# A change to a kernel

A Trainium2 kernel in raw Bass. Each change is traced through the code before it is run; then its result is given, and at the end why.

## The inputs

From the reference program:

~~~python
D_MODEL = 1024
BATCH = 1
SEQ = 512
DEPTH = 2
N_EVEN = (DEPTH + 1) // 2
N_ODD = DEPTH // 2
MIX_WIDTH = D_MODEL
HALF = MIX_WIDTH // 2
ML_HEADS = 4
ML_HD = HALF // ML_HEADS
ML_CHUNK = 64
FOX_HEADS = 8
FOX_HD = HALF // FOX_HEADS
FOX_QBLOCK = 128
SSM_HEADDIM = 64
SSM_HEADS = HALF // SSM_HEADDIM
SSM_GROUPS = 2
SSM_HPG = SSM_HEADS // SSM_GROUPS
SSM_STATE = 128
SSM_CONV = 4
SSM_CHUNK = 128
SSM_CONV_CH = HALF + 2 * SSM_GROUPS * SSM_STATE
POOL_WINDOWS = (2, 4, 8, 16)
POOL_GROUPS = 4
POOL_GW = HALF // POOL_GROUPS
D_FF = 256 * ((8 * D_MODEL // 3 + 255) // 256)
FFN_CONV = 3
EVEN_IN = 4 * HALF + 2 * ML_HEADS + 3 * HALF + FOX_HEADS
ODD_IN = HALF + SSM_CONV_CH + SSM_HEADS + HALF
LN_EPS = 1e-5
ALPHA = (2.0 * DEPTH) ** 0.25
BETA = (8.0 * DEPTH) ** -0.25
DEPTH_2 = 1
GDN_HEADS = 8
GDN_DK = 128
GDN_DV = 128
GDN_CONV = 4
GDN_CHUNK = 64
DSA_HEADS = 8
DSA_KV_HEADS = 2
DSA_DH = 128
IDX_HEADS = 8
IDX_DIM = 64
TOPK_MAX = 256
Q_BLOCK = 128
D_FF_2 = 2816
def setup_inputs(seed=0):
    out = dict(first_inputs(seed))
    for name, value in second_inputs(seed + 1).items():
        if name != "x":
            out[name + "_2"] = value
    return out
def setup_inputs(seed=0):
    import zlib
    import numpy as np
    out = dict(_drawn_inputs(seed))
    spreads = {}
    factors = {'ev_ml_norm': 8.0,
     'od_conv_b': 5.307,
     'od_d_skip': 7.016,
     'od_ssm_norm': 6.774,
     'od_pool_b': 6.859,
     'ffn_conv_b': 4.346,
     'norm1_g_2': 3.493,
     'gdn_norm_g_2': 7.94,
     'idx_k_norm_g_2': 6.529,
     'branch_gate_b_2': 8.0,
     'norm2_g_2': 11.831,
     'ffn_conv_b_2': 11.519,
     'final_g_2': 8.267}
    for name, (base, spread) in spreads.items():
        noise = np.random.default_rng([zlib.crc32(name.encode()), seed]).standard_normal(out[name].shape)
        drawn = base * np.exp(spread * noise) if base else spread * noise
        out[name] = __import__('jax').numpy.asarray(drawn.astype(out[name].dtype))
    for name, factor in factors.items():
        out[name] = (out[name] * factor).astype(out[name].dtype)
    return out
~~~

## The kernel

This version passes the check below. Parts that the changes do not touch are left out, as marked.

~~~python
from contextlib import ExitStack
import numpy as np
import concourse.bass as bass
from concourse import mybir
ALU = mybir.AluOpType
ACT = mybir.ActivationFunctionType
F32 = mybir.dt.float32
BF16 = mybir.dt.bfloat16
F32R = mybir.dt.float32r
AX_X = mybir.AxisListType.X
P = 128
SEQ = 512
TILES = SEQ // P
# ... lines 14 to 18 left out
DEPTH = 2
ALPHA = (2.0 * DEPTH) ** 0.25
# ... lines 21 to 24 left out
TOPK = min(256, SEQ // 4)
# ... lines 26 to 30 left out
POOL_WINDOWS = (2, 4, 8, 16)
BLOCK = 32
XBC_AT = (0, 1, 2, 3, 4, 6, 5, 7)
RUNS = [
    ("small0", 1), ("mq", 4), ("mk", 4), ("mv", 4), ("fv", 4), ("fq", 4), ("fk", 4), ("mo", 4), ("out0", 8),
    ("up0", 2 * FC), ("down0", FC),
    ("small1", 1), ("pool", 4), ("xbc", 8), ("z1", 4), ("out1", 8),
    ("up1", 2 * FC), ("down1", FC),
# ... lines 39 to 42 left out
FIRST, _u = {}, 0
for _name, _n in RUNS:
    FIRST[_name] = _u
# ... lines 46 to 67 left out
    def next(self, *key):
        self.n += 1
        if key:
            self.marks[key] = self.n
        return 1
    def mark(self, *key):
        self.marks[key] = self.n
    def find(self, *key):
        return self.marks.get(key, 1)
def build_program(nc, stream, params, brow, poolw, consts, xt, xn, gains, out, marks):
    with ExitStack() as ctx:
# ... lines 79 to 82 left out
        arena = sb("arena", [P, 62, SEQ])
# ... lines 84 to 87 left out
        with nc.sbuf_tensor("scratch", [P, 16, SEQ], F32) as scratch:
            pass
        xs = sb("xs", [P, 16, SEQ], F32R)
# ... lines 91 to 96 left out
        ones = sb("ones", [P, SEQ])
# ... lines 98 to 100 left out
        bank = [ctx.enter_context(nc.psum_tensor(f"bank{b}", [P, SEQ], F32)) for b in range(8)]
# ... lines 102 to 112 left out
        XT, XN, OUT = by_token(0), by_token(24), by_token(24)
        GB = by_token(20, 2)
# ... lines 115 to 118 left out
        xn_sem, gb_sem = sem("tokens_loaded"), sem("gains_loaded")
        units_done, whi_done, wlo_done = sem("units_done"), sem("weights_high_done"), sem("weights_low_done")
        tensor_out, scalar_out, vector_out, gpsimd_out = sem("tensor_out"), sem("scalar_out"), sem("vector_out"), sem("gpsimd_out")
        tensor_at, scalar_at, vector_at, gpsimd_at = (Counts(marks.setdefault(n, {})) for n in ("tensor", "scalar", "vector", "gpsimd"))
        SCALAR, VECTOR = (scalar_out, scalar_at), (vector_out, vector_at)
        out_sem = sem("out_sem")
        x_sem = [sem(f"input_loaded{q}") for q in range(4)]
        nloads = 2
# ... lines 127 to 133 stand in the diff
            sp.dma_start(ring[:, 0, :], stream[0]).then_inc(ring_sem[0], 16)
            for q in range(4):
                sp.dma_start(U[:, 2 * q:2 * q + 2, :], xt[:, 2 * q:2 * q + 2, :]).then_inc(x_sem[q], 16)
            sp.dma_start(par[:], params).then_inc(par_sem, 16)
            for s in (1, 2, 3):
                sp.dma_start(ring[:, s, :], stream[s]).then_inc(ring_sem[s], 16)
            sp.dma_start(con[:], consts).then_inc(in_sem, 16)
            sp.dma_start(arena[:, 20:22, :], brow.rearrange("a (c n) -> a c n", c=2).to_broadcast([P, 2, SEQ])).then_inc(in_sem, 16)
# ... lines 142 to 144 left out
            for u in range(SLOTS, UNITS):
                if u == FIRST["out0"]:
                    sp.wait_ge(tensor_out, tensor_at.find("ml", "den", ML_HEADS - 1))
                    sp.dma_start(XT, xn).then_inc(xn_sem, 16)
                if u in gains_at:
                    n, semaphore, at, key = gains_at[u]
                    sp.wait_ge(semaphore, at.find(*key))
                    sp.dma_start(GB, gains[n:n + 1].to_broadcast([P, 2, DM])).then_inc(gb_sem, 16)
# ... lines 153 to 174 left out
        pbuf = [arena[:, 44 + 2 * g:46 + 2 * g, :].rearrange("p a n -> p (a n)") for g in range(6)]
# ... lines 176 to 221 left out
        parts_space = {layer: [arena[:, c, :].bitcast(BF16) for c in chunks] for layer, chunks in ((0, (12, 13, 14)), (1, (61, 19, 55)), (2, (54, 55)))}
        def spread_rows(layer, h):
            return parts_space[layer][0][0:72, h * P:(h + 1) * P]
        def parts(layer, which):
            return parts_space[layer][1 + which // 2][:, which % 2 * SEQ:(which % 2 + 1) * SEQ]
# ... lines 227 to 229 left out
        def ml_weights(n):
            return arena[:, n % 3, 0:SEQ - ml_order[n][1] * P]
        def ml_sums(h):
            return arena[:, 6 + h % 2, :]
        def ml_p(n):
            h, j = ml_order[n]
            return ml_sums(h) if j == 0 else arena[:, 3 + n % 3, 0:SEQ - j * P]
# ... lines 237 to 242 left out
        mo_pieces = {MO_FIRST + MO_STEP * j + x: [(("mo", j), k) for k in ks] for j in range(4) for x, ks in enumerate(((0, 1), (2,), (3,), (4, 5), (6,), (7,)))}
# ... lines 244 to 246 left out
        ssm_steps = [dict(h=h, j=j, sel=spread_rows(1, h), rows=parts(1, j)[0:72, j * P:], bias=small[:, 32 + j * 8 + h:33 + j * 8 + h], k=xbc[:, 4 + h // 4, j * P:(j + 1) * P],
                          q=xbc[:, 6 + h // 4, j * P:], v=xpad[:, j, h, :], num=h // 2 % 2, first=j == 0 and h % 2 == 0,
                          kept=arena[:, (50 if h < 4 else 12) + j, 0:SEQ - j * P], fresh=h % 4 == 0, at=(h // 4, j),
# ... lines 250 to 252 left out
        def ssm_weights(n):
            return arena[:, 44 + n % 3, 0:SEQ - ssm_steps[n]["j"] * P]
        def ssm_p(n):
            return arena[:, 47 + n % 3, 0:SEQ - ssm_steps[n]["j"] * P]
# ... lines 257 to 259 left out
        z_pieces = {Z_STEP * j + x: [(j, k) for k in ks] for j in range(4) for x, ks in enumerate(((0, 1), (2,), (3,), (4,), (5,), (6,), (7,)))}
# ... lines 261 to 263 left out
        fox_steps = [dict(w=(i + 1) * P, q=fq[:, h // 2, i * P:(i + 1) * P], k=fk[:, h, 0:(i + 1) * P],
                          more=[(spread_rows(0, h), parts(0, 1)[0:72, 0:(i + 1) * P], 0, (i + 1) * P), (idb[:], mqb[:], i * P, (i + 1) * P)],
                          v=[fv[:, j, h, :] for j in range(i + 1)], ob=c % 2, oc=i * P, start=h % 2 == 0, stop=h % 2 == 1,
                          claim=i == 0 and h % 2 == 0, last=i == TILES - 1 and h % 2 == 1, o=c, dst=4 + c)
                     for c in range(4) for i in range(TILES) for h in (2 * c, 2 * c + 1)]
        dsa_steps = [dict(w=(i + 1) * P, q=dq[:, h, i * P:(i + 1) * P], k=dk[:, h // 4, 0:(i + 1) * P],
                          more=[(idb[:], madd[:, i, 0:(i + 1) * P] if i else mqb[:], 0, (i + 1) * P)],
                          v=[dv[:, j, (h // 4) * P:(h // 4 + 1) * P] for j in range(i + 1)], ob=h % 2, oc=i * P, start=True, stop=True,
                          claim=i == 0, last=i == TILES - 1, o=h, dst=h)
                     for h in range(DSA_HEADS) for i in range(TILES)]
        for steps, work in ((fox_steps, arena[:, 24:31, :]), (dsa_steps, arena[:, 48:55, :])):
            for n, st in enumerate(steps):
                st["ps"], st["ts"] = work[:, n % 4, :], work[:, 4 + n % 3, :]
        @block.tensor
        def _(pe):
# ... lines 279 to 290 left out
            def run_units(name, prog, operand=None, after=None, j0=0, middle=None):
                for j in range(j0, COUNT[name]):
# ... lines 293 to 304 left out
                    reader[b] = (prog, ("read", name, j))
# ... lines 306 to 331 left out
            def token_parts(name, slot, ready):
                n, u0 = COUNT[name], FIRST[name]
                waited, claimed, done = set(), set(), {}
                def part(j, tt, half):
                    if (j, tt, half) in done:
                        return done[j, tt, half]
                    if j not in waited:
                        waited.add(j)
                        unit_split(u0 + j)
                    if (j, tt) not in waited:
                        waited.add((j, tt))
# ... lines 343 to 376 left out
            def turn(name, tt):
                src = XN if name[:3] == "rms" else XT
                pe.wait_ge(vector_out, vector_at.find("normed", name, tt))
                for g in range(2):
                    for c in range(4 * g, 4 * g + 4):
                        m = nc.tensor.transpose(bank[2 * tt + g][:, (c % 4) * P:(c % 4 + 1) * P], src[:, tt, c * P:(c + 1) * P], ident)
                    m.then_inc(tensor_out, tensor_at.next("turned", name, tt, g))
# ... lines 384 to 403 left out
            def ssd():
                for n in range(SSM_SLOTS):
                    if n < len(ssm_steps):
# ... lines 407 to 413 left out
                        m.then_inc(tensor_out, tensor_at.next("ssd", "e", n))
                        reader[b] = (SCALAR, ("ssd", "w", n))
                        if st["fresh"]:
# ... lines 417 to 422 left out
                            m.then_inc(tensor_out, tensor_at.next("ssd", "s", n))
# ... lines 424 to 426 left out
                    if n >= 2:
# ... lines 428 to 431 left out
                        pe.wait_ge(vector_out, vector_at.find("ssd", "p", k))
                        m = nc.tensor.matmul(bank[st["num"]][:, st["j"] * P:], st["v"], ssm_p(k), start=st["first"], stop=st["last"])
                        m.then_inc(tensor_out, tensor_at.next("ssd", "pv", k))
# ... lines 435 to 474 left out
            def attention(name, steps, between=None):
                N = len(steps)
                for n in range(N + 3):
                    if n < N:
# ... lines 479 to 481 left out
                        if name == "fox" and n % 8 == 0:
                            pe.wait_ge(vector_out, vector_at.find("read", "fq", n // 8))
# ... lines 484 to 508 left out
                        m.then_inc(tensor_out, tensor_at.next(name, "pv", k))
# ... lines 510 to 644 left out
                token_products("out1", out1_part, "ln1_1", head=4, tiles=((0, 1, 3), (2,)))
# ... lines 646 to 831 left out
        def _(act):
            A = nc.scalar.activation
            split = [0]
            def split_units(end):
                for v in range(split[0], min(end, UNITS - 1) + 1):
                    act.wait_ge(ring_sem[v % SLOTS], 16 * (v // SLOTS + 1))
                    A(whi[:, v % SLOTS, :], ring[:, v % SLOTS, :], ACT.Copy).then_inc(whi_done, 1)
                split[0] = max(split[0], end + 1)
# ... lines 840 to 867 left out
            def token_norm(name, nxt, eps, gain, bias=None, first=None):
                split_units(FIRST[name] + COUNT[name] + 1)
                source = 14 if bias is None else 13
                for tt in range(TILES):
                    if first is not None:
                        act.wait_ge(vector_out, vector_at.find("variance", first[0], tt))
                        A(stats(tt, 16, 17), stats(tt, 13, 14), ACT.Sqrt, bias=epsilon(first[1])).then_inc(scalar_out, scalar_at.next("root", first[0], tt))
                    act.wait_ge(vector_out, vector_at.find("variance", nxt, tt))
                    A(stats(tt, 15, 16), stats(tt, source, source + 1), ACT.Sqrt, bias=epsilon(eps)).then_inc(scalar_out, scalar_at.next("root", nxt, tt))
                    if gain is None:
                        continue
                    for g in range(2):
                        act.wait_ge(tensor_out, tensor_at.find("turned", nxt, tt, g))
                        for c in range(4 * g, 4 * g + 4):
                            A(U[:, c, tt * P:(tt + 1) * P], bank[2 * tt + g][:, (c % 4) * P:(c % 4 + 1) * P], ACT.Identity, scale=col(gain, c),
                              bias=0.0 if bias is None else col(bias, c)).then_inc(scalar_out, scalar_at.next("x32", nxt, tt, g))
                        act.wait_ge(scalar_out, scalar_at.n)
                        A(xhi[:, 4 * g:4 * g + 4, tt * P:(tt + 1) * P], U[:, 4 * g:4 * g + 4, tt * P:(tt + 1) * P], ACT.Copy).then_inc(scalar_out, scalar_at.next("xh", nxt, tt, g))
# ... lines 886 to 899 left out
                            act.wait_ge(tensor_out, tensor_at.find(name, "pv", k - 3))
# ... lines 901 to 903 left out
                        act.wait_ge(tensor_out, tensor_at.find(name, "pv", n - 3))
# ... lines 905 to 907 left out
            def mlstm():
                for n in range(ML_SLOTS):
                    if n < ML_STEPS:
# ... lines 911 to 916 left out
                        A(ml_weights(n), bank[2 if n % 2 == 0 else 6][:, 0:SEQ - j * P], ACT.Exp, bias=small[:, j * 4 + h:j * 4 + h + 1]).then_inc(scalar_out, scalar_at.next("ml", "w", n))
                    head_norms(n)
                    key_unit(n)
            def key_unit(n):
# ... lines 921 to 923 left out
                if name == "fk":
# ... lines 925 to 927 left out
                    for e in range(2):
                        p0 = 64 * e
                        A(fk[p0:p0 + 64, 2 * j + e, :], bank_of("fk", j)[p0:p0 + 64, :], ACT.Identity, bias=col("b_fk", j, p0, p0 + 64)).then_inc(scalar_out, scalar_at.next("read", "fk", j))
            def head_norms(n):
# ... lines 932 to 938 left out
                if x == 0 and 0 <= h < ML_HEADS:
                    act.wait_ge(tensor_out, tensor_at.find("ml", "pv", 4 * h + 3))
# ... lines 941 to 949 left out
            def beside_fox(n):
                head_norms(ML_SLOTS + n)
                key_unit(ML_SLOTS + n)
                if n in mo_evacuate:
                    j = mo_evacuate[n]
                    act.wait_ge(units_done, FIRST["mo"] + j + 1)
                    A(gate[:, j, :], bank[7][:], ACT.Exp, bias=small[:, 32 + j:33 + j], scale=-1.0).then_inc(scalar_out, scalar_at.next("read", "mo", j))
# ... lines 957 to 971 left out
            def ssd():
                for n in range(SSM_SLOTS):
                    if n < len(ssm_steps):
                        st, W = ssm_steps[n], SEQ - ssm_steps[n]["j"] * P
                        if n == 0:
                            act.wait_ge(vector_out, vector_at.find("gate1", "cols"))
                            act.wait_ge(vector_out, vector_at.find("pooled", 3))
                        act.wait_ge(tensor_out, tensor_at.find("ssd", "e", n))
                        if n >= 3:
                            act.wait_ge(vector_out, vector_at.find("ssd", "p", n - 3))
                        A(ssm_weights(n), bank[2 + n % 2][:, 0:W], ACT.Exp, bias=st["bias"]).then_inc(scalar_out, scalar_at.next("ssd", "w", n))
                        if st["fresh"]:
                            act.wait_ge(tensor_out, tensor_at.find("ssd", "s", n))
                            A(st["kept"], bank[4 + n % 2][:, 0:W], ACT.Copy).then_inc(scalar_out, scalar_at.next("ssd", "kept", st["at"]))
# ... lines 986 to 1053 left out
            for j in range(4):
                unit_done("mk", j)
                A(mk[:, j, :], bank_of("mk", j)[:], ACT.Identity, bias=col("b_mk", j)).then_inc(scalar_out, scalar_at.next("read", "mk", j))
# ... lines 1057 to 1066 left out
            if True:
# ... lines 1068 to 1073 left out
                for j in range(8 + 1):
# ... lines 1075 to 1078 left out
                    if j >= 1:
                        at = XBC_AT[j - 1]
                        act.wait_ge(vector_out, vector_at.find("read", "xbc", j - 1))
# ... lines 1082 to 1098 left out
                token_norm("out1", "ln1_1", LN_EPS, "ln1_g1", "ln1_b1")
                scalar_at.mark("stage", "ln1_1")
                ffn(1)
                token_norm("down1", "rms1", RMS_EPS, "norm1", first=("ln2_1", LN_EPS))
# ... lines 1103 to 1109 left out
                A(row[59][0:8, :], b[32:40, :], ACT.Sigmoid).then_inc(scalar_out, scalar_at.next("read", "small2", 0))
# ... lines 1111 to 1137 left out
                def between_heads(n):
# ... lines 1139 to 1141 left out
                    if k == DC:
                        act.wait_ge(units_done, FIRST["z2b"] + j + 1)
                        A(z2[:, 4 + j, :], bank[7][:], ACT.Copy).then_inc(scalar_out, scalar_at.next("read", "z2b", j))
                attention("dsa", dsa_steps, between_heads)
                act.wait_ge(units_done, FIRST["z2b"] + COUNT["z2b"])
                A(z2[:, 7, :], bank[7][:], ACT.Copy).then_inc(scalar_out, scalar_at.next("read", "z2b", 3))
                stage_end(act, scalar_at, "dsa")
            if True:
                def gate_column(x, c, g, hh):
                    return small[:, c * 40 + 8 * x + 4 * g + hh:c * 40 + 8 * x + 4 * g + hh + 1]
                def decay(dst, b, c, g, *key):
                    for hh in range(4):
                        ng = small[:, 160 + c * 8 + 4 * g + hh:161 + c * 8 + 4 * g + hh]
                        A(dst[:, hh, :], tile(b)[:, hh, :], ACT.Exp, bias=ng).then_inc(scalar_out, scalar_at.next(*key))
                for j in range(24):
# ... lines 1157 to 1159 left out
                    if 1 <= j <= 16:
                        done = arena[:, 24 + gqkv_at[j - 1], :]
                        act.wait_ge(vector_out, vector_at.find("read", "gqkv", j - 1))
# ... lines 1163 to 1183 left out
                for j in range(DC):
# ... lines 1185 to 1188 left out
                    A(gate_high[:, j % 2, :], bank_of("gatea", j)[:], ACT.Tanh, bias=small[:, 216 + j:217 + j], scale=0.5).then_inc(scalar_out, scalar_at.next("read", "gatea", j))
                    A(z2[:, j, :], z2[:, j, :], ACT.Silu).then_inc(scalar_out, scalar_at.next("z2", j))
                    act.wait_ge(vector_out, vector_at.find("read", "gqkv", 16 + j))
# ... lines 1192 to 1236 left out
                token_norm("out2", "rms2", RMS_EPS, "norm2")
                scalar_at.mark("stage", "rms2")
            ffn(2)
            token_norm("down2", "rmsf", RMS_EPS, None)
        @block.gpsimd
        def _(pool):
# ... lines 1243 to 1248 left out
            def residual(n, name):
                pool.wait_ge(gb_sem, 16 * (n + 1))
                pool.wait_ge(tensor_out, tensor_at.find("turned", name, TILES - 1, 1))
                for tt in range(TILES):
                    for i, op in enumerate((ALU.mult, ALU.add)):
                        for half in (0, 1):
                            h = slice(half * SEQ, (half + 1) * SEQ)
                            if i:
                                pool.wait_ge(gpsimd_out, gpsimd_at.find("gained", name, tt, half))
                            nc.gpsimd.tensor_tensor(XT[:, tt, h], XT[:, tt, h], GB[:, i, h], op).then_inc(gpsimd_out, gpsimd_at.next("gained" if i == 0 else "shifted", name, tt, half))
                gpsimd_at.mark("res", name)
            residual(0, "ln1_0")
            gpsimd_at.mark("stage", "ln2_0")
            pool.wait_ge(tensor_out, tensor_at.find("stage", "ln2_0"))
            pool.wait_ge(scalar_out, scalar_at.find("stage", "ln2_0"))
# ... lines 1264 to 1281 stand in the diff
            pool.wait_ge(tensor_out, tensor_at.find("stage", "rms1"))
            pool.wait_ge(scalar_out, scalar_at.find("stage", "rms1"))
            pool.wait_ge(vector_out, vector_at.find("stage", "rms1"))
            nc.gpsimd.memset(ikp, 0.0).then_inc(gpsimd_out, gpsimd_at.next("pads2"))
            gpsimd_at.mark("stage", "topk")
            gpsimd_at.mark("stage", "dsa")
            pool.wait_ge(units_done, FIRST["gatea"] + COUNT["gatea"])
            for G in gdn_work:
# ... lines 1290 to 1293 left out
            for c, g, part in gdn_order:
                t, G = (c, g), gdn_work[g]
                if part == 0:
# ... lines 1297 to 1303 left out
                    for dst, b, x in (("t5", 0, 0), ("t5", 2, 1), ("t6", 0, 0), ("t6", 1, 1)):
                        q = slice(b * BLOCK, (b + 1) * BLOCK)
                        nc.gpsimd.tensor_copy(G[dst][q, :, BLOCK * x:BLOCK * (x + 1)], lower_diag[q, m, :]).then_inc(gpsimd_out, gpsimd_at.next("placed", t))
# ... lines 1307 to 1314 left out
                elif part == 9 and c < TILES - 1:
                    cs = slice(c * P, (c + 1) * P)
                    pool.wait_ge(vector_out, vector_at.find("scaled", t))
                    nc.gpsimd.tensor_tensor(MIX[:, 4 * g:4 * g + 4, cs], MIX[:, 4 * g:4 * g + 4, cs], G["kbg"], ALU.add).then_inc(gpsimd_out, gpsimd_at.next("mixed", t))
# ... lines 1319 to 1321 left out
        def _(dve):
# ... lines 1323 to 1325 left out
            def split_units(end):
                for v in range(split[0], min(end, UNITS - 1) + 1):
                    dve.wait_ge(whi_done, v + 1)
                    V.tensor_tensor(wlo[:, v % SLOTS, :], ring[:, v % SLOTS, :], whi[:, v % SLOTS, :], ALU.subtract).then_inc(wlo_done, 1)
                split[0] = max(split[0], end + 1)
# ... lines 1331 to 1343 left out
            def moments(tt, half):
                h = slice(half * SEQ, (half + 1) * SEQ)
                dve.wait_ge(vector_out, vector_at.n)
                V.bn_stats(stats(tt, 6 * half, 6 * half + 6), XT[:, tt, h]).then_inc(vector_out, vector_at.next())
# ... lines 1348 to 1350 left out
            def mean_square(tt, *key):
                dve.wait_ge(vector_out, vector_at.n)
                STT(stats(tt, 14, 15), stats(tt, 12, 13), stats(tt, 12, 13), stats(tt, 13, 14), ALU.mult, ALU.add).then_inc(vector_out, vector_at.next(*key))
# ... lines 1354 to 1357 left out
            def token_norm(name, nxt, factor, kind, ready):
                end = FIRST[name] + COUNT[name]
                split_units(end + 1)
                ready()
                for tt in range(TILES):
                    for half in (0, 1):
                        h = slice(half * SEQ, (half + 1) * SEQ)
                        if (tt, half) == (TILES - 1, 1):
                            dve.wait_ge(units_done, end)
                        else:
                            dve.wait_ge(tensor_out, tensor_at.find(name, "sum", tt, half))
                        STT(XT[:, tt, h], XT[:, tt, h], factor, bank[2 * tt + half][:], ALU.mult, ALU.add).then_inc(vector_out, vector_at.next())
                        moments(tt, half)
                        if tt and half == 0 and kind != "final":
                            low(nxt, tt - 1, 0)
                    if kind == "layer":
                        gather(tt, "variance", nxt, tt)
                    elif kind == "both":
                        gather(tt, "variance", "ln2_1", tt)
                    else:
                        gather(tt)
                        mean_square(tt, "variance", nxt, tt)
                    if tt and kind != "final":
                        low(nxt, tt - 1, 1)
                    if kind == "both":
                        inverse_root("ln2_1", tt, 16)
                        STT(XT[:, tt, :], XT[:, tt, :], stats(tt, 12, 13), GB[:, 0, :], ALU.subtract, ALU.mult).then_inc(vector_out, vector_at.next())
                        dve.wait_ge(vector_out, vector_at.n)
                        STT(XT[:, tt, :], XT[:, tt, :], stats(tt, 16, 17), GB[:, 1, :], ALU.mult, ALU.add).then_inc(vector_out, vector_at.next())
                        moments(tt, 0)
                        moments(tt, 1)
                        gather(tt)
                        mean_square(tt, "variance", nxt, tt)
                    inverse_root(nxt, tt)
                    if kind == "layer":
                        V.tensor_scalar(XT[:, tt, :], XT[:, tt, :], stats(tt, 12, 13), stats(tt, 15, 16), ALU.subtract, ALU.mult).then_inc(vector_out, vector_at.next("normed", nxt, tt))
                    elif kind == "final":
                        STT(OUT[:, tt, :], XT[:, tt, :], stats(tt, 15, 16), GB[:, 0, :], ALU.mult, ALU.mult).then_inc(vector_out, vector_at.next("out", tt))
                    else:
                        V.tensor_scalar(XN[:, tt, :], XT[:, tt, :], stats(tt, 15, 16), None, ALU.mult).then_inc(vector_out, vector_at.next("normed", nxt, tt))
                if kind != "final":
                    low(nxt, TILES - 1, 0)
                    low(nxt, TILES - 1, 1)
            def conv(name, j, dst, u, taps):
                for n, (shift, w) in enumerate(taps):
                    STT(dst[:, shift:], u[:, 0:SEQ - shift], w, dst[:, shift:], ALU.mult, ALU.add).then_inc(vector_out, vector_at.next())
                    if n < len(taps) - 1:
                        dve.wait_ge(vector_out, vector_at.n)
                vector_at.mark("read", name, j)
            def attention(name, steps, between=None):
                N = len(steps)
                for n in range(N + 4):
                    if name == "dsa" and n >= 4 and steps[n - 4]["last"]:
                        st = steps[n - 4]
                        dve.wait_ge(tensor_out, tensor_at.find(name, "pv", n - 4))
                        V.tensor_tensor(MIX[:, st["dst"], :], MIX[:, st["dst"], :], bank[st["ob"]][:], ALU.mult).then_inc(vector_out, vector_at.next(name, "o", st["o"]))
# ... lines 1414 to 1427 left out
            def mlstm():
                for n in range(ML_SLOTS):
                    if n < ML_STEPS:
# ... lines 1431 to 1435 left out
                        if n >= 3:
                            dve.wait_ge(tensor_out, tensor_at.find("ml", "pv", n - 3))
                            dve.wait_ge(vector_out, vector_at.n)
                        V.tensor_tensor(ml_p(n), ml_weights(n), bank[3][:, 0:SEQ - j * P], ALU.mult).then_inc(vector_out, vector_at.next("ml", "p", n))
                    if n >= 2 and ml_order[n - 2][1]:
                        h, j = ml_order[n - 2]
                        total = ml_sums(h)[:, j * P:]
                        dve.wait_ge(tensor_out, tensor_at.find("ml", "pv", 4 * h))
                        dve.wait_ge(vector_out, vector_at.n)
                        V.tensor_tensor(total, total, ml_p(n - 2), ALU.add).then_inc(vector_out, vector_at.next("ml", "summed", h))
                    head_norms(n)
                    query_unit(n)
            def query_unit(n):
# ... lines 1449 to 1451 left out
                if name == "fq":
                    unit_done("fq", j)
                    V.tensor_scalar(fq[:, j, :], bank_of("fq", j)[:], col("b_fq", j), 64 ** -0.5, ALU.add, ALU.mult).then_inc(vector_out, vector_at.next("read", "fq", j))
            def head_norms(n):
# ... lines 1456 to 1470 left out
                if x == 0 and 0 <= h < ML_HEADS:
                    dve.wait_ge(tensor_out, tensor_at.find("hn", "ms", h))
                    dve.wait_ge(vector_out, vector_at.n)
                    V.tensor_tensor(scale[h % 2], bank[7][:], floor[h % 2], ALU.add).then_inc(vector_out, vector_at.next("hn", "var", h))
# ... lines 1475 to 1477 left out
            def beside_fox(n):
# ... lines 1479 to 1484 left out
                if n in mo_evacuate:
                    j = mo_evacuate[n]
                    dve.wait_ge(scalar_out, scalar_at.find("read", "mo", j))
                    V.tensor_scalar(gate[:, j, :], gate[:, j, :], 1.0, 1e38, ALU.add, ALU.min).then_inc(vector_out, vector_at.next("mo", "one", j))
# ... lines 1489 to 1492 left out
            def ssd():
                for n in range(SSM_SLOTS):
                    if n < len(ssm_steps):
                        st = ssm_steps[n]
                        dve.wait_ge(scalar_out, scalar_at.find("ssd", "w", n))
                        dve.wait_ge(scalar_out, scalar_at.find("ssd", "kept", st["at"]))
                        if n >= 3:
                            dve.wait_ge(tensor_out, tensor_at.find("ssd", "pv", n - 3))
                        V.tensor_tensor(ssm_p(n), ssm_weights(n), st["kept"], ALU.mult).then_inc(vector_out, vector_at.next("ssd", "p", n))
                    if n in z_evacuate:
# ... lines 1503 to 1505 left out
                        V.tensor_scalar(gate[:, j, :], gate[:, j, :], 1.0, 1e38, ALU.add, ALU.min).then_inc(vector_out, vector_at.next("z1", "one", j))
                    if n - 2 in z_evacuate:
                        j = z_evacuate[n - 2]
                        dve.wait_ge(scalar_out, scalar_at.find("z1", "gate", j))
                        V.tensor_tensor(gate[:, j, :], gate[:, j, :], bank_of("z1", j)[:], ALU.mult).then_inc(vector_out, vector_at.next("read", "z1", j))
                    if n in pair_done:
                        c = pair_done[n]
                        dve.wait_ge(tensor_out, tensor_at.find("ssd", "pv", 8 * c + 7))
                        STT(ys[:, c, :], xbc[:, c, :], col("d_skip", c), bank[c % 2][:], ALU.mult, ALU.add).then_inc(vector_out, vector_at.next("ssd", "fin", c))
                        dve.wait_ge(vector_out, vector_at.n)
                        V.tensor_tensor(ys[:, c, :], ys[:, c, :], gate[:, c, :], ALU.mult).then_inc(vector_out, vector_at.next("ssmn", "x", c))
                    if 30 <= n < 33:
                        split_units(FIRST["out1"] + n - 27)
# ... lines 1519 to 1522 left out
            def ffn(l):
                up, down, cols = f"up{l}", f"down{l}", f"ffn{l}"
                u0, d0 = FIRST[up], FIRST[down]
                for j in range(2 * FC):
# ... lines 1527 to 1532 left out
                    STT(acc[:, s, 1:], u[:, 0:SEQ - 1], col(cols, 4 * j + 1), acc[:, s, 1:], ALU.mult, ALU.add).then_inc(vector_out, vector_at.next())
                    dve.wait_ge(vector_out, vector_at.n)
                    STT(acc[:, s, 2:], u[:, 0:SEQ - 2], col(cols, 4 * j), acc[:, s, 2:], ALU.mult, ALU.add).then_inc(vector_out, vector_at.next("conv", l, j))
# ... lines 1536 to 1545 left out
            def clear_parts(layer):
                V.tensor_copy(parts_space[layer][0], con[:, K_SEL:K_SEL + 8 * P]).then_inc(vector_out, vector_at.next())
                for space in parts_space[layer][1:]:
                    V.memset(space, 0.0).then_inc(vector_out, vector_at.next())
            def split_copies(layer, which, src, c0, rest):
                to, src, rest = parts(layer, which)[:, c0:], src[0:72, c0:], rest[0:72, c0:]
# ... lines 1552 to 1554 left out
                for n, left in ((40, src), (8, rest)):
                    V.tensor_tensor(rest[0:n, :], left[0:n, :], to[0:n, :], ALU.subtract).then_inc(vector_out, vector_at.next())
                    dve.wait_ge(vector_out, vector_at.n)
                    V.tensor_copy(to[0:n, :], rest[0:n, :]).then_inc(vector_out, vector_at.next("parts", layer))
                    dve.wait_ge(vector_out, vector_at.n)
            def split_rows(layer, which, src, n, c0, rest, mid):
                to, src, rest, mid = parts(layer, which)[:, c0:], src[0:n, c0:], rest[0:n, c0:], mid[0:n, c0:SEQ]
# ... lines 1562 to 1571 left out
                V.tensor_copy(to[64:64 + n, :], rest).then_inc(vector_out, vector_at.next("parts", layer))
# ... lines 1573 to 1582 left out
            absolute("gate0", ("read", "small0", 0))
# ... lines 1584 to 1588 left out
            V.tensor_tensor_scan(row[59], ones[:], row[58], 0.0, ALU.mult, ALU.add).then_inc(vector_out, vector_at.next())
# ... lines 1590 to 1601 left out
            for j in range(4):
                unit_done("mq", j)
                V.tensor_scalar(mq[:, j, :], bank_of("mq", j)[:], col("b_mq", j), P ** -0.5, ALU.add, ALU.mult).then_inc(vector_out, vector_at.next("read", "mq", j))
# ... lines 1605 to 1609 left out
            for which, (src, n) in enumerate(((row[64], 4), (row[61], 8), (row[60], 4))):
# ... lines 1611 to 1615 left out
            for tt in range(TILES):
# ... lines 1617 to 1619 left out
                V.tensor_tensor(mv[:, tt, :], bank[moving_bank("mv", tt)][:], bias_v[:, 0, :], ALU.add).then_inc(vector_out, vector_at.next("read", "mv", tt))
                dve.wait_ge(vector_out, vector_at.n)
                V.tensor_reduce(means, by_head, AX_X, ALU.add).then_inc(vector_out, vector_at.next())
                dve.wait_ge(vector_out, vector_at.n)
                spread = means.rearrange("p (h a) -> p h a", a=1).to_broadcast([P, ML_HEADS, P])
                STT(by_head, spread, -1.0 / P, by_head, ALU.mult, ALU.add).then_inc(vector_out, vector_at.next("centred", tt))
                split_units(FIRST["fv"] + tt + AHEAD - 1)
            for tt in range(TILES):
                unit_done("fv", COUNT["fv"] - 1)
                for e in range(2):
                    dst = fv[:, tt, :, :].rearrange("p (c e) d -> p c e d", e=2)[:, :, e, 64 * e:64 * e + 64]
                    src = bank[4 + tt][:].rearrange("p (c e d) -> p c e d", e=2, d=64)[:, :, e, :]
                    row_bias = bias_v[:, 1, :].rearrange("p (c e d) -> p c e d", e=2, d=64)[:, :, e, :]
                    V.tensor_tensor(dst, src, row_bias, ALU.add).then_inc(vector_out, vector_at.next("read", "fv", tt))
# ... lines 1634 to 1636 left out
            token_norm("out0", "ln1_0", ALPHA, "layer", lambda: dve.wait_ge(xn_sem, 16))
            vector_at.mark("stage", "ln1_0")
            ffn(0)
            token_norm("down0", "ln2_0", ALPHA, "layer", lambda: dve.wait_ge(gpsimd_out, gpsimd_at.find("res", "ln1_0")))
            vector_at.mark("stage", "ln2_0")
            if True:
                split_units(FIRST["pool"] + 2)
                absolute("gate1", ("read", "small1", 0))
                dve.wait_ge(scalar_out, scalar_at.find("gate1", "ln"))
                STT(row[58], row[56], 0.0, row[57], ALU.max, ALU.add).then_inc(vector_out, vector_at.next())
# ... lines 1647 to 1651 left out
                dve.wait_ge(vector_out, vector_at.n)
                for j in range(TILES):
                    V.tensor_tensor_scan(row[60 + j][0:72, j * P:], ones[0:72, j * P:], row[59][0:72, j * P:], 0.0, ALU.mult, ALU.add).then_inc(vector_out, vector_at.next())
                    split_units(FIRST["pool"] + j + AHEAD)
                vector_at.mark("gate1", "rows")
                clear_parts(1)
                for j in range(TILES):
# ... lines 1659 to 1667 stand in the diff
                    dve.wait_ge(vector_out, vector_at.n)
                    V.tensor_tensor(out[:, 0:16], small[:, 64 + 16 * g:80 + 16 * g], u[:, 16:32], ALU.subtract).then_inc(vector_out, vector_at.next("pooled", g))
                def scaled_values(c):
                    dve.wait_ge(tensor_out, tensor_at.find("xt", c))
                    dve.wait_ge(gpsimd_out, gpsimd_at.find("values_clear"))
                    steps = small[:, 0:32].rearrange("p (t h) -> p t h", h=SSM_HEADS)
                    for e in range(2):
                        h, d = 2 * c + e, slice(64 * e, 64 * e + 64)
                        V.tensor_tensor(xpad[:, :, h, d], bank[4 + c % 2][:].rearrange("p (t d) -> p t d", t=TILES)[:, :, d], steps[:, :, h:h + 1].to_broadcast([P, TILES, 64]), ALU.mult).then_inc(vector_out, vector_at.next("xp", c))
                for j in range(8):
# ... lines 1678 to 1686 left out
                    if 1 <= j < 5:
                        pooled(j - 1)
                    if 4 <= j:
                        scaled_values(j - 4)
                vector_at.mark("stage", "in1")
                passing("xbc")
                ssd()
                operand_low(7)
                dve.wait_ge(scalar_out, scalar_at.find("ssmn", "root"))
                dve.wait_ge(vector_out, vector_at.n)
                for k in range(4):
# ... lines 1698 to 1704 stand in the diff
                    dve.wait_ge(gpsimd_out, gpsimd_at.find("res", "ln1_1"))
                    dve.wait_ge(gb_sem, 16 * 4)
                token_norm("down1", "rms1", ALPHA, "both", ready)
                vector_at.mark("stage", "ln2_1")
                vector_at.mark("stage", "rms1")
                split_units(FIRST["ik"] + 1)
                absolute("gate2", ("pre2",))
                dve.wait_ge(scalar_out, scalar_at.find("gate2", "ln"))
                STT(row[58], row[56], 0.0, row[57], ALU.max, ALU.add).then_inc(vector_out, vector_at.next())
                unit_done("ik", 0)
                V.tensor_copy(row[65], bank_of("ik", 0)[:]).then_inc(vector_out, vector_at.next("read", "ik", 0))
# ... lines 1716 to 1719 left out
                for c in range(TILES):
                    split_units(FIRST["iq"] + c + 1)
                    V.tensor_tensor_scan(row[62][0:8, c * P:(c + 1) * P], ones[0:8, 0:P], row[61][0:8, c * P:(c + 1) * P], 0.0, ALU.mult, ALU.add).then_inc(vector_out, vector_at.next())
                    dve.wait_ge(vector_out, vector_at.n)
                    V.tensor_scalar(row[63][0:8, c * P:(c + 1) * P], row[62][0:8, c * P:(c + 1) * P], -1.0, row[62][0:8, (c + 1) * P - 1:(c + 1) * P], ALU.mult, ALU.add).then_inc(vector_out, vector_at.next())
# ... lines 1725 to 1747 left out
                for tt in range(TILES):
                    unit_done("dv", 1)
                    V.tensor_copy(dv[:, tt, :], bank[4 + tt][:, 0:256]).then_inc(vector_out, vector_at.next("read", "dv", tt))
                n = 0
                for i in range(1, TILES):
                    sc = score[:, i, 0:(i + 1) * P]
                    for h in range(IDX_HEADS):
# ... lines 1755 to 1760 left out
                        else:
                            STT(sc, r, w, sc, ALU.mult, ALU.add).then_inc(vector_out, vector_at.next("sc", n))
                            dve.wait_ge(vector_out, vector_at.n)
                        n += 1
                    V.tensor_tensor(score[:, i, i * P:(i + 1) * P], score[:, i, i * P:(i + 1) * P], con[:, K_MQ:K_MQ + P], ALU.add).then_inc(vector_out, vector_at.next())
# ... lines 1766 to 1785 left out
            if True:
# ... lines 1787 to 1836 left out
                for j in range(DC):
# ... lines 1838 to 1843 left out
                    dve.wait_ge(scalar_out, scalar_at.find("read", "gatea", j))
                    dve.wait_ge(scalar_out, scalar_at.find("z2", j))
                    STT(z2[:, j, :], gate_high[:, j % 2, :], 1.0, z2[:, j, :], ALU.add, ALU.mult).then_inc(vector_out, vector_at.next("gated", j))
# ... lines 1847 to 1850 left out
                for c, g, part in gdn_order:
# ... lines 1852 to 1886 left out
                    elif part == 8:
                        dve.wait_ge(scalar_out, scalar_at.find("sq", t))
                        dve.wait_ge(gpsimd_out, gpsimd_at.find("qq", t))
                        STT(G["gam"], G["qq"], RMS_EPS * P * P, G["gam"], ALU.mult, ALU.add).then_inc(vector_out, vector_at.next("sq", t))
                        STT(gated, tile(b + 1), small[:, 224:225], z2[:, 4 * g:4 * g + 4, cs], ALU.mult, ALU.mult).then_inc(vector_out, vector_at.next("og", t))
                        if c < TILES - 1:
                            dve.wait_ge(tensor_out, tensor_at.find("s", t))
                            for hh in range(4):
                                if c:
                                    STT(state[:, g, hh, :], state[:, g, hh, :], decays[:, hh:hh + 1], tile(b + 2)[:, hh, :], ALU.mult, ALU.add).then_inc(vector_out, vector_at.next("s", t))
                                else:
                                    V.tensor_copy(state[:, g, hh, :], tile(b + 2)[:, hh, :]).then_inc(vector_out, vector_at.next("s", t))
                    elif part == 9:
# ... lines 1900 to 1902 left out
                        if c == TILES - 1:
                            dve.wait_ge(vector_out, vector_at.n)
                            V.tensor_tensor(MIX[:, 4 * g:4 * g + 4, cs], MIX[:, 4 * g:4 * g + 4, cs], gated, ALU.add).then_inc(vector_out, vector_at.next("mixed", t))
# ... lines 1906 to 1915 left out
            token_norm("down2", "rmsf", 1.0, "final", lambda: dve.wait_ge(gb_sem, 16 * 5))
# ... lines 1917 to 1961 left out
    cut = lambda a, b: w2[:, a:b]
# ... lines 1963 to 2031 left out
~~~

## The check

Each version is built for the chip and then run in the instruction-level simulator with its race detector on. The run must end, and the outputs must be finite and agree with the reference within bounds. A version can fail by a data race, a semaphore race, a deadlock, NaN or inf, wrong values, a read of memory that it has not written, or a refusal by the build. The simulator fills memory that was never written with NaN and refuses most reads of bytes that still belong to an earlier tile.

## Change 1, to the kernel above

~~~diff
--- before.py
+++ after.py
@@ -127,7 +127,7 @@
         ctx.enter_context(nc.allow_low_precision(reason="0/1 and mask constants"))
         block = ctx.enter_context(nc.Block())
         gains_at = {FIRST["out0"] + 6: (0, vector_out, vector_at, ("xl", "mix0", DC - 1)), FIRST["down0"]: (1, gpsimd_out, gpsimd_at, ("res", "ln1_0")),
-                    FIRST["out1"] + 6: (2, gpsimd_out, gpsimd_at, ("res", "ln2_0")), FIRST["down1"]: (3, gpsimd_out, gpsimd_at, ("res", "ln1_1")),
+                    FIRST["out1"] + 6: (2, vector_out, vector_at, ("res", "ln2_0")), FIRST["down1"]: (3, gpsimd_out, gpsimd_at, ("res", "ln1_1")),
                     FIRST["down2"]: (4, vector_out, vector_at, ("xl", "mix2", TILES - 1))}
         @block.sync
         def _(sp):
@@ -1264,18 +1264,6 @@
             pool.wait_ge(vector_out, vector_at.find("stage", "ln2_0"))
             nc.gpsimd.memset(arena[:, 44:56, :].rearrange("p (g a) n -> p g (a n)", a=2)[:, :, 0:16], 0.0).then_inc(gpsimd_out, gpsimd_at.next("pads1"))
             nc.gpsimd.memset(arena[:, 36:44, :], 0.0).then_inc(gpsimd_out, gpsimd_at.next("values_clear"))
-            for g, w in enumerate(POOL_WINDOWS):
-                pool.wait_ge(scalar_out, scalar_at.find("read", "pool", g))
-                if g:
-                    pool.wait_ge(vector_out, vector_at.find("pooled", g - 1))
-                cur, s, n = pbuf[g], 1, 0
-                while s < w:
-                    dst = pbuf[4 + n % 2]
-                    pool.wait_ge(gpsimd_out, gpsimd_at.n)
-                    nc.gpsimd.tensor_tensor(dst[:, 16:16 + SEQ], cur[:, 16:16 + SEQ], cur[:, 16 - s:16 - s + SEQ], ALU.add).then_inc(gpsimd_out, gpsimd_at.next("pool_sum", g))
-                    cur, s, n = dst, 2 * s, n + 1
-            pool.wait_ge(tensor_out, tensor_at.find("ssd", "pv", 25))
-            residual(1, "ln2_0")
             residual(2, "ln1_1")
             for st in ("ln2_1", "rms1"):
                 gpsimd_at.mark("stage", st)
@@ -1659,9 +1647,14 @@
                     split_copies(1, j, row[60 + j], j * P, arena[:, 32, :])
                     split_units(FIRST["xbc"] + j)
                 def pooled(g):
-                    w = POOL_WINDOWS[g]
-                    cur, u = pbuf[4 + (g % 2)], pbuf[g]
-                    dve.wait_ge(gpsimd_out, gpsimd_at.find("pool_sum", g))
+                    w, u = POOL_WINDOWS[g], pbuf[g]
+                    dve.wait_ge(scalar_out, scalar_at.find("read", "pool", g))
+                    cur, s, n = u, 1, 0
+                    while s < w:
+                        dst = pbuf[4 + n % 2]
+                        V.tensor_tensor(dst[:, 16:16 + SEQ], cur[:, 16:16 + SEQ], cur[:, 16 - s:16 - s + SEQ], ALU.add).then_inc(vector_out, vector_at.next())
+                        dve.wait_ge(vector_out, vector_at.n)
+                        cur, s, n = dst, 2 * s, n + 1
                     out = U[:, 4 + g, :]
                     STT(out, cur[:, 16:16 + SEQ], 1.0 / w, u[:, 16:16 + SEQ], ALU.mult, ALU.subtract).then_inc(vector_out, vector_at.next())
                     V.tensor_tensor(small[:, 64 + 16 * g:80 + 16 * g], cur[:, 16:32], con[:, K_CNT + 16 * g:K_CNT + 16 * g + 16], ALU.mult).then_inc(vector_out, vector_at.next())
@@ -1698,7 +1691,14 @@
                     STT(MIX[:, k, :], ys[:, k, :], col("ssm_norm", k), RSTD, ALU.mult, ALU.mult).then_inc(vector_out, vector_at.next("ssmn", "out", k))
                 for k in range(4):
                     operand_low(k)
-                token_norm("out1", "ln1_1", ALPHA, "layer", lambda: dve.wait_ge(gpsimd_out, gpsimd_at.find("res", "ln2_0")))
+                dve.wait_ge(gb_sem, 16 * 2)
+                dve.wait_ge(tensor_out, tensor_at.find("turned", "ln2_0", TILES - 1, 1))
+                for tt in range(TILES):
+                    split_units(FIRST["out1"] + 4 + min(tt, 1))
+                    V.tensor_tensor(XT[:, tt, :], XT[:, tt, :], GB[:, 0, :], ALU.mult).then_inc(vector_out, vector_at.next())
+                    dve.wait_ge(vector_out, vector_at.n)
+                    V.tensor_tensor(XT[:, tt, :], XT[:, tt, :], GB[:, 1, :], ALU.add).then_inc(vector_out, vector_at.next("res", "ln2_0"))
+                token_norm("out1", "ln1_1", ALPHA, "layer", lambda: dve.wait_ge(vector_out, vector_at.n))
                 vector_at.mark("stage", "ln1_1")
                 ffn(1)
                 def ready():
~~~

### Trace

1. The diff in order.
 - `gains_at`: the GB load at `FIRST["out1"] + 6` waits on `vector_out` instead of `gpsimd_out`, key `("res", "ln2_0")`.
 - GpSimd: the window-sum loop (`pbuf[0..5]`, `pool_sum`), the wait on `("ssd", "pv", 25)` and `residual(1, "ln2_0")` go.
 - `pooled(g)`: VectorE makes the window sums in `pbuf[4]` and `pbuf[5]`.
 - Before `token_norm("out1", ...)`: VectorE multiplies and shifts XT by GB; `ready` waits on `vector_out`.

2. Load hunk. `gains_at` entry 2 needs `vector_at.find("res", "ln2_0")`. The new loop calls `vector_at.next("res", "ln2_0")` at tt = 0..3, so the mark keeps the count of tt = 3. Each second op follows a wait for its first, and the count covers all four tiles. The DMA cannot overwrite GB while the residual still reads it.

3. Can that wait close a cycle? The sync queue stops before unit out1+6. Ahead of `res`, VectorE asks for `split_units(FIRST["out1"] + 4 + min(tt, 1))`: out1+4, then out1+5 three times. Neither is out1+6. In `ssd()`, `if 30 <= n < 33: split_units(FIRST["out1"] + n - 27)` asks for out1+3, +4 and +5. There are 32 steps (8 heads, 4 tiles) and the product lags by two, so n = 32 is reached and the new calls find the units already split. `token_norm` asks for out1+9 only after the residual. ScalarE's printed `token_norm` may stop on out1+6, but its splits of +4 and +5 come first in the `v` loop. No printed cycle appears.

4. Values expected by that residual. `dve.wait_ge(gb_sem, 16 * 2)` asks for 32: load 0 gives 16, load 1 gives 32. Load 2 cannot begin before `res`, so 32 means that loads 0 and 1 have landed. Load 1 was issued after `("res", "ln1_0")`, and load 3 still waits for `("res", "ln1_1")`. The chain stays serial.

5. XT. The removed `residual` waited for `turned ln2_0` of tile 3, half 1; the new code has the same wait, so PE has finished its transposes of XT. Multiply then add uses GB rows 0 and 1, as before. Between the two stands `dve.wait_ge(vector_out, vector_at.n)`, needed because the Trainium skill says VectorE's pipeline flush does not make a same-engine read after write safe. Neighbouring tt touch different XT rows. `ready` waits for the last add. All operands are fp32 in SBUF and start at partition 0, so the two-input quadrant hazard does not arise.

6. The removed `("ssd", "pv", 25)` wait only delayed GpSimd. `residual(2, "ln1_1")` now follows the memsets, but its own waits are `gb_sem` 48 and `turned ln1_1`. Load 3's bytes come after `res ln2_0`, and `turned ln1_1` follows `normed` on VectorE. Its XT writes therefore come after the VectorE residual. A hidden `gpsimd_at.find("res", "ln2_0")` would fall back to 1; no printed one remains.

7. Window sums by hand.
 - g = 0, w = 2: s = 1 writes `pbuf[4]`; `cur` is `pbuf[4]`.
 - g = 1, w = 4: s = 1 writes `pbuf[4]`, s = 2 writes `pbuf[5]`.
 - g = 3, w = 16: s = 1, 2, 4, 8 write 4, 5, 4, 5; `cur` is `pbuf[5]`.
 The old selection `pbuf[4 + (g % 2)]` names the same buffers. The largest shift reads column 16 - 8 = 8, inside the row. Each add is followed by a full wait before its result is read. Values agree.

8. Reuse of `pbuf[4]` at g = 1: g = 0's last reader is the product into `small`. A `dve.wait_ge(vector_out, vector_at.n)` stands before the final subtract, so that reader has finished. The final subtract reads `u` and `small`, not the sum buffer. No write-after-read gap.

9. `pbuf[5]` spans chunks 54 and 55, and columns 16:528 reach the first 16 fp32 of chunk 55, which is also `parts_space[1][2]`. That is 32 bf16 columns of `parts(1, 2)`. PE reads `parts(1, 2)[0:72, 2 * P:]`, columns 256 onward, so the bytes are disjoint. The memset of that chunk is on VectorE, and completion waits in `split_copies` come before the sums.

10. ScalarE later writes chunks 44..46 (`ssm_weights`) and 50..53 (`kept`). At n = 0 it waits for `("pooled", 3)`, which follows the last sum on VectorE. Closed for the new readers and writers.

11. Pads. The adds read `cur[:, 16 - s:...]`, so of the pads at most columns 8..15 of pbuf 0..5, zeroed on GpSimd as `("pads1")`. Formerly `pool.wait_ge(gpsimd_out, gpsimd_at.n)` ordered this. VectorE now waits only for `("read", "pool", g)` on ScalarE. Its wait for `values_clear`, which comes after `pads1`, is in `scaled_values`, first called at j = 4, after `pooled(0)` at j = 1 and even after `pooled(3)`. Does anything order the pads earlier? The GpSimd `stage ln2_0` mark stands before the memset, so stage waits do not cover it. The ScalarE lines that write `pbuf[g]` and post `("read", "pool", g)` are left out, as are lines of the VectorE loop. A wait on `pads1` there would order it transitively. The printed text gives the increment a name of its own, separate from `values_clear`, while increments awaited only by running count are usually written `next()`; that points to a named waiter but does not prove one. The printed lines leave this open.

12. Weighing. Residual, gain loads, ring order, sum values and buffer reuse all close on printed lines. The riskiest new access is VectorE's read of the pad columns. Its order rests on the producer of `("read", "pool", g)`, which is not printed, so no printed line closes it. If it is unordered, the failure is a data race between the GpSimd memset and the first window add. No printed line establishes a fault, and the separately named `pads1` increment leans toward an ordered evacuation. The forecast is a narrow pass, with a data race as the alternative.

Verdict before the run: it passes the check (chance of passing: 56 in 100).

### Result

The version passed the check. It also gave the right result on a Trainium2 chip.

## Why change 1 passed

A near version deadlocked:

~~~text
DeadlockException: Deadlock detected!
simulate(): machine quiescent with 25 timeline(s) still parked — deadlock:
  core 0 I-13721: parked on SemWait { wait: SyncWait { sync_type: semaphore, id: 103, ant_name: Some("ring_loaded0"), wait_mode: sem_ge_imm, wait_value: Some(352), wait_reg: None }, receive_overhead_ns: 8 }
  core 0 I-15642: parked on SemWait { wait: SyncWait { sync_type: semaphore, id: 110, ant_name: Some("gains_loaded"), wait_mode: sem_ge_imm, wait_value: Some(48), wait_reg: None }, receive_overhead_ns: 8 }
[cut]
~~~

From that version to this one:

~~~diff
--- before.py
+++ after.py
@@ -1695,5 +1695,5 @@
                 dve.wait_ge(tensor_out, tensor_at.find("turned", "ln2_0", TILES - 1, 1))
                 for tt in range(TILES):
-                    split_units(FIRST["out1"] + 4 + tt)
+                    split_units(FIRST["out1"] + 4 + min(tt, 1))
                     V.tensor_tensor(XT[:, tt, :], XT[:, tt, :], GB[:, 0, :], ALU.mult).then_inc(vector_out, vector_at.next())
                     dve.wait_ge(vector_out, vector_at.n)
~~~

It could most easily have broken in the weight ring. On the sync queue the gains load before unit `FIRST["out1"] + 6` waits for `("res", "ln2_0")`, which VectorE posts only with the last add of its four-tile loop; that unit's own ring load is queued behind it. So VectorE must not ask for unit +6 inside the loop. `split_units(FIRST["out1"] + 4 + min(tt, 1))` asks for +4, +5, +5, +5, and both units are loaded ahead of the wait.

The near version asked for +4, +5, +6, +7. At tt = 2 `dve.wait_ge(whi_done, v + 1)` needs ScalarE's split of +6, which needs the ring load, which needs `res`, which comes only with the last add, at tt = 3: a cycle. The message fits. `gains_loaded` at 48 is `16 * 3`, the GpSimd wait of `residual(2, "ln1_1")` for the withheld load. `ring_loaded0` at 352 is 16 × 22, likely ScalarE waiting for unit +6; the message gives no unit, and `SLOTS` is not printed.

The rule comes from the code: an engine must not need a unit queued behind a DMA that waits for that engine's own later result.

The trace in hindsight. The forecast was right. Step 3 decided it: it compared the requests +4 and +5 with the gated unit +6, and noted that ScalarE splits +4 and +5 before it can stop on +6. Step 6 writes load 3 for what step 4 counts as load 2, the one that brings `gb_sem` to 48. Step 12 ranked the pad columns as riskiest, whereas the near run shows that the split index was the narrow place. Step 11 rested on left-out lines, those that post `("read", "pool", g)`, and leaned on the name `pads1` as a guess. The pass shows that the simulator found no race there, and the chip's result was right, but which unprinted line orders the memset is not shown. Step 3 also rested on the unprinted value of `SSM_SLOTS`.

To carry over. When a residual moves to an engine that also splits ring units, and a queued DMA waits for that residual, compare the highest unit requested before the residual ends with the first unit queued behind that DMA.
